# A change to a kernel

A Trainium2 kernel in raw Bass. Each change is traced through the code before it is run; then its result is given, and at the end why.

## The inputs

From the reference program:

~~~python
D_MODEL = 1024
BATCH = 1
SEQ = 256
DEPTH = 1
HEAD_DIM = 64
N_HEADS_MOBA = 8
N_HEADS_SB = 8
MOBA_WIDTH = N_HEADS_MOBA * HEAD_DIM
SB_WIDTH = N_HEADS_SB * HEAD_DIM
N_BRANCHES = 2
IN_WIDTH = 3 * MOBA_WIDTH + 3 * SB_WIDTH + N_BRANCHES * D_MODEL
MOBA_BLOCK = 256
MOBA_TOPK = 3
MOBA_Q_CHUNK = 16
SB_Q_BLOCK = 128
D_FF = 2816
CONV_WIDTH = 3
REL_BUCKETS = 32
REL_MAX_DIST = 128
NORM_EPS = 1e-6
NEG_INF = -1e30
DEPTH_2 = 2
GRID_W = 64
CTX_LEN = 256
EPS = 1e-6
A_WIDTH = D_MODEL // 2
A_CONV_W = 31
B_GROUPS = 4
B_WIDTH = D_MODEL // 2
B_GROUP_DIM = B_WIDTH // B_GROUPS
C_WIDTH = D_MODEL // 2
C_CONV_W = 3
N_Q_HEADS = (D_MODEL // 2) // HEAD_DIM
N_KV_HEADS = max(N_Q_HEADS // 4, 1)
Q_GROUP = N_Q_HEADS // N_KV_HEADS
ATT_WIDTH = N_Q_HEADS * HEAD_DIM
KV_WIDTH = N_KV_HEADS * HEAD_DIM
WINDOW = 128
BLOCK = 128
ROPE_BASE = 10000.0
NEG_INF_2 = -1e30
EVEN_IN = 3 * A_WIDTH + 2 * B_WIDTH
EVEN_MIX = A_WIDTH + B_WIDTH
ODD_MIX = C_WIDTH + ATT_WIDTH
def setup_inputs(seed=0):
    out = dict(first_inputs(seed))
    for name, value in second_inputs(seed + 1).items():
        if name != "x":
            out[name + "_2"] = value
    return out
def setup_inputs(seed=0):
    import zlib
    import numpy as np
    out = dict(_drawn_inputs(seed))
    spreads = {}
    factors = {'b_conv': 4.628,
     'ctx_2': 16.248,
     'c_ctx_2': 7.575,
     'e_norm_2': 8.0,
     'e_b_mod_2': 5.238,
     'e_a_conv_b_2': 8.0,
     'e_a_ln_g_2': 8.0,
     'e_a_ln_b_2': 8.0,
     'e_a_pw_b_2': 8.0,
     'o_norm_2': 7.673,
     'o_b_mod_2': 3.637,
     'o_sink_2': 8.0,
     'final_norm_2': 8.43}
    for name, (base, spread) in spreads.items():
        noise = np.random.default_rng([zlib.crc32(name.encode()), seed]).standard_normal(out[name].shape)
        drawn = base * np.exp(spread * noise) if base else spread * noise
        out[name] = __import__('jax').numpy.asarray(drawn.astype(out[name].dtype))
    for name, factor in factors.items():
        out[name] = (out[name] * factor).astype(out[name].dtype)
    return out
~~~

## The kernel

This version passes the check below. Parts that the changes do not touch are left out, as marked.

~~~python
import numpy as np
from contextlib import ExitStack
import concourse.bass as bass
from concourse import mybir
F32 = mybir.dt.float32
F32R = mybir.dt.float32r
BF16 = mybir.dt.bfloat16
ALU = mybir.AluOpType
ACT = mybir.ActivationFunctionType
AX_X = mybir.AxisListType.X
P = 128
T = 256
D = 1024
KT = D // P
HD = 64
# ... lines 16 to 18 left out
RAW = 4
SPL = 3
EPS = 1e-6
NEG = -1e30
BIG = 3.0e38
QK = 0.125
LIN_QKV, LIN_GATE, LIN_BR, LIN_OUT, LIN_FFN = 0, 12, 20, 24, 28
LIN_EIN = LIN_FFN + 3 * FF_STEPS
LIN_PW = LIN_EIN + 10
LIN_EOUT = LIN_PW + 1
# ... lines 29 to 36 stand in the diff
ADA_SC_M, ADA_SH_M, ADA_GT_M, ADA_SH_F, ADA_SC_F, ADA_GT_F = 0, 4, 8, 12, 16, 20
E_SC, E_SH, E_GT, O_SC, O_SH, O_GT = 24, 28, 32, 36, 40, 44
CONV_W = 31
CONV_VECTOR = {2: [(0, 0, 13)], 3: [(0, 13, 25)], 4: [(0, 25, 31), (2, 0, 4)], 5: [(2, 4, 16)], 6: [(2, 16, 28)],
               7: [(2, 28, 31), (3, 0, 14)], 8: [(3, 14, 31)]}
CONV_SCALAR = {2: [(1, 0, 7)], 3: [(1, 7, 14)], 4: [(1, 14, 21)], 5: [(1, 21, 28)], 6: [(1, 28, 31), (3, 0, 6)],
               7: [(3, 6, 17)], 8: [(3, 17, 28)], 9: [(3, 28, 31)]}
PRODS = 3
def stream_order():
    order = [("lin", 0)] + [("mod", m) for m in range(MOD_FIRST)]
# ... lines 47 to 76 left out
VEC = {}
_at = 0
for _n, _s in VEC_SIZES:
    VEC[_n] = _at
    _at += _s
N_VEC = _at
C0 = {"ident": 0, "ones": 128}
# ... lines 84 to 89 left out
def build(nc, xs_d, cond_d, vec_d, rel_d, w_d, fw_d, c0_d, c1_d, c2_d, c3_d, diff_d, out_d):
    ctx = ExitStack()
    with ctx:
        def sb(name, shape, dt=F32):
            return ctx.enter_context(nc.sbuf_tensor(name, shape, dt))
        sems = {}
        def sem(name):
            if name not in sems:
                sems[name] = ctx.enter_context(nc.semaphore(name))
            return sems[name]
        raw = sb("raw", [P, RAW, CHUNK])
        w_hi = sb("w_hi", [P, SPL, CHUNK], F32R)
        w_lo = sb("w_lo", [P, SPL, CHUNK], F32R)
        h_hi = sb("h_hi", [P, KT, 2 * T], F32R)
        h_lo = sb("h_lo", [P, KT, 2 * T], F32R)
        g_hi = sb("g_hi", [P, 2, T], F32R)
        g_lo = sb("g_lo", [P, 2, T], F32R)
        xs = sb("xs", [P, KT, 2 * T])
        vec = sb("vec", [P, N_VEC])
        c0 = sb("c0", [P, N_C0])
        modv = sb("modv", [P, 4 * N_MOD])
        coef = sb("coef", [P, 48])
# ... lines 112 to 117 stand in the diff
        att = sb("att", [P, 7 * 384])
        rstd = sb("rstd", [P, 2 * T])
        bank = [ctx.enter_context(nc.psum_tensor(f"bank{i}", [P, 512], F32)) for i in range(4)]
        wide = ctx.enter_context(nc.psum_tensor("wide", [P, 4, 512], F32))
        proj = arena[:, 0:6144].rearrange("p (c n) -> p c n", n=512)
        gate = arena[:, 6144:10240]
        cond_ada = gate[:, 3072:4096]
        onehot = gate[0:33, 2048:2432]
        urow = gate[0:8, 2432:2816]
        norm_tmp = att[:, 0:2048].rearrange("p (k n) -> p k n", n=T)
# ... lines 128 to 130 left out
        trev = consts[:, 1152:1152 + TREV * T].rearrange("p (h n) -> p h n", n=T)
        anti8, tri8, all8 = (consts[:, P * i:P * (i + 1)] for i in range(3))
        past, bound = consts[:, 384:768], consts[:, 768:1152]
        prob, sb_t, sb_r, sb_e = (att[:, 384 * i:384 * (i + 1)] for i in range(4))
        pt = [att[:, 384 * 4:384 * 5], att[:, 384 * 5:384 * 6]]
        aw = att[:, 384 * 6:384 * 7]
# ... lines 137 to 140 left out
        cos_l = consts[:, 0:512].rearrange("p (l n) -> p l n", n=T)
        sin_l = consts[:, 512:1024].rearrange("p (l n) -> p l n", n=T)
        dft_d = att[:, 2048:2304]
        fw = consts[:, 1024:1536]
        fold = consts[:, 1024:2048].rearrange("p (g c n) -> p g c n", g=4, c=2)
# ... lines 146 to 153 left out
        four = [att[:, 0:512], att[:, 512:1024]]
        conv_prod = [att[:, 1024 + 512 * n:1536 + 512 * n] for n in range(PRODS)]
        q_raw = arena[:, 0:1024]
        q_rot = arena[:, 1024:2048].rearrange("p (t n) -> p t n", n=T)
        k_all = arena[:, 2048:2560]
        k_raw = arena[:, 2560:2816]
        v_tok = arena[:, 3072:3584].rearrange("p (t n) -> p t n", n=P)
        rot_tmp = arena[:, 3584:4608]
        ccx = arena[:, 4608:4608 + 4 * 258].rearrange("p (t n) -> p t n", n=258)
        cb = arena[:, 5696:6720].rearrange("p (t n) -> p t n", n=T)
        cg_ag = arena[:, 6720:8768].rearrange("p (t n) -> p t n", n=T)
# ... lines 165 to 172 stand in the diff
            return modv[:, mod_col(m, t, v):mod_col(m, t, v) + 1]
        def shift_col(base, k, v=0):
            return modc(base + k // 2, k % 2, v)
        def conv_part(t, k, engine):
            acc, src = conv[:, t, :].rearrange("p (s n) -> p s n", s=2), u_pad[:, t, :, k:k + T]
            if t == 3:
                s = 0 if engine == "vector" else 1
                acc, src = acc[:, s, :], src[:, s, :]
            return acc, src
        def mod_row(base, v):
            return modv[:, 4 * base:4 * base + 16].rearrange("p (k v) -> p k v", v=2)[:, :, v]
        class Steps:
            def __init__(self, eng, name):
                self.eng, self.sem, self.base, self.off = eng, sem(name), 0, 0
            def mark(self, ins):
                self.base += 1
                ins.then_inc(self.sem, 1)
            def value(self):
                return self.off + self.base
            def wait(self):
                self.eng.wait_ge(self.sem, self.value())
# ... lines 194 to 209 left out
        def _(sp):
            def load(r, slot, freed=None):
                if freed is not None:
                    sp.wait_ge(sem("lo_done" if freed[0] == "lin" else "mod_done"), freed[1] + 1)
                src = w_d[bass.ds(r, 1), :, :].rearrange("a p n -> (a p) n")
                sp.dma_start(raw[:, slot, :], src).then_inc(sem(f"arrived{slot}"), 16)
# ... lines 216 to 231 left out
            for half in range(2):
                sp.wait_ge(sem("last_done"), 4 * (half + 1))
                sp.dma_start(out_d[:, 4 * half:4 * half + 4, :], xs[:, 4 * half:4 * half + 4, 0:T]).then_inc(sem("stored"), 16)
            sp.wait_ge(sem("stored"), 32)
        @block.gpsimd
        def _(pool):
            pool.memset(zeros[:, :], 0.0).then_inc(sem("zeros_set"), 1)
            for h in range(NH):
                pool.wait_ge(sem("sb_ln"), h + 1)
                pool.wait_ge(sem("sb_relu"), h + 1)
                nc.gpsimd.tensor_tensor(sb_r, sb_r, sb_t, ALU.add).then_inc(sem("sb_sum"), 1)
# ... lines 243 to 273 left out
        def _(act):
# ... lines 275 to 279 left out
            act.dma_start(c0[:, :], c0_d).then_inc(sem("c0_loaded"), 16)
            act.dma_start(vec[:, :], vec_d).then_inc(sem("vec_loaded"), 16)
            def split(j, slot=None, rslot=None, arrived=None):
                if isinstance(j, int):
                    if j >= N_LIN:
                        return
                    r = RAW_OF_LIN[j]
                    slot, rslot, arrived = j % SPL, r % RAW, 16 * (r // RAW + 1)
                act.wait_ge(sem(f"arrived{rslot}"), arrived)
                if not isinstance(j, int) or j >= SPL:
                    act.wait_ge(sem("lin_done"), LIN_OPEN + j - (SPL - 1))
                nc.scalar.copy(w_hi[:, slot, :], raw[:, rslot, :]).then_inc(sem("hi_done"), 1)
# ... lines 292 to 311 left out
            def shift_hi(name):
                n, s, _, (sh, v), before = NORMS[name]
                for k in range(KT):
                    act.wait_ge(sem("normed"), before + k + 1)
                    nc.scalar.activation(h_hi[:, k, s * T:(s + 1) * T], norm_tmp[:, k, :], ACT.Identity,
                                         bias=shift_col(sh, k, v), scale=1.0).then_inc(sem("norm_hi"), 1)
# ... lines 318 to 344 left out
                    act.wait_ge(sem("lin_done"), LIN_OPEN + j + 1)
# ... lines 346 to 350 left out
            for h in range(NH + 1):
# ... lines 352 to 373 left out
                if h < NH:
                    act.wait_ge(sem("neg_max"), h + 1)
                    for qt, (a, b) in enumerate(((0, 128), (128, 384))):
                        nc.scalar.activation(prob[:, a:b], wide[:, 0, a:b], ACT.Exp, bias=small[:, 2 + qt:3 + qt], scale=QK,
                                             accum_out=small[:, 4 + qt:5 + qt]).then_inc(sem("exp_done"), 1)
# ... lines 379 to 393 left out
                    act.wait_ge(sem("lin_done"), LIN_OPEN + j + 1)
# ... lines 395 to 422 left out
            def conv_first(which, dst, c):
                for t in range(2):
                    tile = 2 * c + t + (22 if which else 0)
                    nc.scalar.activation(dst[:, t, :], bank[which][:, t * T:(t + 1) * T], ACT.Identity,
                                         bias=col("b_conv", tile), scale=col("w_conv", 88 + tile)).then_inc(sem("tap2"), 1)
            split(LIN_FFN + 2)
            act.wait_ge(sem("lin_done"), LIN_OPEN + LIN_FFN + 1)
            conv_first(0, cv, 0)
            split(LIN_FFN + 3)
            act.wait_ge(sem("lin_done"), LIN_OPEN + LIN_FFN + 2)
# ... lines 433 to 441 left out
                act.wait_ge(sem("lin_done"), LIN_OPEN + j + 1)
# ... lines 443 to 445 left out
                act.wait_ge(sem("lin_done"), LIN_OPEN + j + 2)
# ... lines 447 to 451 left out
                act.wait_ge(sem("lin_done"), LIN_OPEN + j + 3)
# ... lines 453 to 455 left out
            for k in range(KT):
                act.wait_ge(sem("ffn_down_evac"), k + 1)
                nc.scalar.activation(norm_tmp[:, k, :], xs[:, k, 0:T], ACT.Square).then_inc(sem("squares"), 1)
                nc.scalar.activation(gain_sq[:, k, :], xs[:, k, 0:T], ACT.Square,
                                     scale=col("g_final", k)).then_inc(sem("squares"), 1)
            act.wait_ge(sem("sumsq"), 4)
            nc.scalar.activation(rstd[:, 0:T], bank[2][:, 0:T], ACT.Ln, bias=EPS_AP,
                                 scale=1.0 / D).then_inc(sem("sumsq_read"), 1)
# ... lines 464 to 486 left out
            for i in range(10):
                split(LIN_EIN + i + 2)
                for t, k0, k1 in CONV_SCALAR.get(i, ()):
                    act.wait_ge(sem("glu_done"), 1 if t == 1 else 2)
                    act.wait_ge(sem("pads_set"), 2)
                    for k in range(k0, k1):
                        acc, src = conv_part(t, k, "scalar")
                        if k == 0:
                            nc.scalar.activation(acc, src, ACT.Identity, bias=col("a_conv_b", t),
                                                 scale=col("a_conv_w", t)).then_inc(sem("conv_opened"), 1)
# ... lines 497 to 501 left out
                        nc.scalar.activation(prod, src, ACT.Copy,
                                             scale=col("a_conv_w", 4 * k + t)).then_inc(sem("prod_ready"), 1)
                        n_prod += 1
                act.wait_ge(sem("lin_done"), LIN_OPEN + LIN_EIN + i + 1)
                src = chunk_banks(i)
                if i < 4 and i % 2 == 0:
                    ins = nc.scalar.copy(u_pad[:, i:i + 2, :, 15:15 + T], src.rearrange("p t (s n) -> p t s n", s=2))
                elif i < 4:
                    if i == 3:
                        act.wait_ge(sem("glu_done"), 1)
                    ins = nc.scalar.activation(glu, src, ACT.Sigmoid)
                elif i < 6:
                    ins = nc.scalar.copy(b_val[:, 2 * (i - 4):2 * (i - 4) + 2, :], src)
                else:
                    t = 2 * (i - 6)
                    ins = nc.scalar.activation(sgate[:, t:t + 2, :], src, ACT.Silu)
                ins.then_inc(sem("ein_evac"), 1)
# ... lines 519 to 529 left out
            me.wait()
            nc.scalar.activation(rstd[:, :], rstd[:, :], ACT.Exp, scale=-0.5).then_inc(sem("ln_rstd"), 1)
            preload(ACT.Silu)
            silu_at = []
            for t in range(5):
                if t < 4:
                    act.wait_ge(sem("ln_scaled"), t + 1)
                    me.mark(nc.scalar.activation(conv[:, t, :], conv[:, t, :], ACT.Silu, bias=col("ln_b", t),
                                                 scale=col("ln_g", t)))
                    silu_at.append(me.value())
                if t:
                    act.wait_ge(me.sem, silu_at[t - 1])
                    nc.scalar.copy(h_hi[:, t - 1, :], conv[:, t - 1, :]).then_inc(sem("u_hi"), 1)
            split(LIN_PW + 2)
            for t in range(4):
                act.wait_ge(sem("y_a"), t + 1)
                nc.scalar.copy(h_hi[:, 4 + t, :], ln_tmp[:, t, :]).then_inc(sem("y_hi"), 1)
            act.wait_ge(sem("lin_done"), LIN_OPEN + LIN_PW + 1)
            for t in range(4):
                act.wait_ge(sem("y_b"), t + 1)
                nc.scalar.copy(h_hi[:, t, :], y_b[:, t, :]).then_inc(sem("y_hi"), 1)
            act.wait_ge(sem("u_lo"), 4)
            act.dma_start(c3, c3_d).then_inc(sem("c3_loaded"), 16)
            for i in range(4):
                split(LIN_EOUT + i + 2)
# ... lines 555 to 557 left out
            rstd_of("odd_ctx")
            shift_hi("odd_x")
            shift_hi("odd_ctx")
            for i in range(3):
                j = LIN_OIN + i
                split(j + 2)
                act.wait_ge(sem("lin_done"), LIN_OPEN + j + 1)
                if i < 2:
                    nc.scalar.copy(q_raw[:, 512 * i:512 * (i + 1)], wide[:, i, :]).then_inc(sem("q_raw"), 1)
                else:
# ... lines 568 to 613 stand in the diff
        def _(dve):
            me = Steps(dve, "dve_steps")
            def mod(m, rslot, arrived, j, slot, both=None):
                if both is None:
                    both = E_SC <= m < O_GT
                    vecs = ((0, cond_ada),) if m < E_SC else ((0, cond[:, 0, :]), (1, cond[:, 1, :]))[:1 + both]
                else:
                    vecs = ((0, cond[:, 0, :]), (1, cond[:, 1, :])) if both else ((0, cond_ada),)
                dve.wait_ge(sem(f"arrived{rslot}"), arrived)
                if not isinstance(j, int) or j >= SPL:
                    dve.wait_ge(sem("lin_done"), LIN_OPEN + j - (SPL - 1))
                if not isinstance(m, int) or m:
                    dve.wait_ge(sem("mod_done"), m)
                for v, c in vecs:
                    if v:
                        me.mark(last)
                        me.wait()
                    for t in range(2):
                        last = nc.vector.scalar_tensor_tensor(
                            w_lo[:, slot, D * t:D * (t + 1)], raw[:, rslot, D * t:D * (t + 1)], 1.0, c, ALU.mult, ALU.mult,
                            accum_out=modv[:, bass.ds(4 * m + 2 * t + v, 1)])
# ... lines 635 to 644 left out
            def split(j, slot=None, rslot=None, mod_before=None, done=0):
                if isinstance(j, int):
                    if j >= N_LIN:
                        return
                    slot, rslot = j % SPL, RAW_OF_LIN[j] % RAW
                if isinstance(j, int):
                    for mod_before in mods_before(j)[done:]:
                        mod_static(mod_before, j)
                    mod_before = (mods_before(j) or [None])[-1]
                if mod_before is not None:
                    dve.wait_ge(sem("mod_done"), mod_before + 1)
                dve.wait_ge(sem("hi_done"), j + 1)
                nc.vector.tensor_tensor(w_lo[:, slot, :], raw[:, rslot, :], w_hi[:, slot, :].bitcast(F32),
                                        ALU.subtract).then_inc(sem("lo_done"), 1)
            def coefficients(at, gain, scale_cols):
                nc.vector.scalar_tensor_tensor(coef[:, at:at + 8], scale_cols, 1.0, vec[:, VEC[gain]:VEC[gain] + 8],
                                               ALU.add, ALU.mult).then_inc(sem("coef_ready"), 1)
            batches = []
            def mod_bias(m0, m1):
# ... lines 664 to 666 left out
                dst, bias = modv[:, a:b], vec[:, VEC["mod_bias"] + a:VEC["mod_bias"] + b]
                if one:
                    dst, bias = (z.rearrange("p (c v) -> p c v", v=2)[:, :, 0] for z in (dst, bias))
                nc.vector.tensor_tensor(dst, dst, bias, ALU.add).then_inc(sem("mod_biased"), 1)
# ... lines 671 to 747 left out
            for i in range(4):
                split(LIN_BR + i + 2)
                n, two = i // 2, i % 2
                dve.wait_ge(sem("lin_done"), LIN_OPEN + LIN_BR + i + 1)
                if i == 0:
                    dve.wait_ge(sem("gates_ready"), 1)
                src = wide[:, 2 * two:2 * two + 2, :].rearrange("p b n -> p (b n)")
# ... lines 755 to 770 left out
                dve.wait_ge(sem("lin_done"), LIN_OPEN + LIN_OUT + i + 1)
# ... lines 772 to 776 left out
            def conv_taps(which, dst, c):
# ... lines 778 to 783 left out
                for t in range(2):
                    tile = 2 * c + t + (22 if which else 0)
                    ins = nc.vector.scalar_tensor_tensor(dst[:, t, 2:T], bank[which][:, t * T:(t + 1) * T - 2],
# ... lines 787 to 818 left out
                        dve.wait_ge(sem("lin_done"), LIN_OPEN + LIN_EIN)
# ... lines 820 to 830 left out
            for i in range(10):
# ... lines 832 to 841 left out
                for t, k0, k1 in CONV_VECTOR.get(i, ()):
                    dve.wait_ge(sem("glu_done"), 1 if t == 0 else 2)
                    dve.wait_ge(sem("pads_set"), 2)
                    for k in range(k0, k1):
                        acc, src = conv_part(t, k, "vector")
                        if k == 0:
                            ins = nc.vector.tensor_scalar(acc, src, col("a_conv_w", t), col("a_conv_b", t), ALU.mult, ALU.add)
                        else:
                            dve.wait_ge(sem("conv_tap"), taps)
                            ins = nc.vector.scalar_tensor_tensor(acc, src, col("a_conv_w", 4 * k + t), acc, ALU.mult, ALU.add)
                        ins.then_inc(sem("conv_tap"), 1)
                        taps += 1
            dve.wait_ge(sem("ln_sum"), 1)
            for t in range(4):
                nc.vector.scalar_tensor_tensor(conv[:, t, :], bank[2][:, :], -1.0 / 512, conv[:, t, :],
                                               ALU.mult, ALU.add).then_inc(sem("centered"), 1)
            dve.wait_ge(sem("ln_rstd"), 1)
            for t in range(6):
                if t < 4:
                    nc.vector.tensor_tensor(conv[:, t, :], conv[:, t, :], rstd[:, :], ALU.mult).then_inc(sem("ln_scaled"), 1)
                if t >= 2:
                    dve.wait_ge(sem("u_hi"), t - 1)
                    nc.vector.tensor_tensor(h_lo[:, t - 2, :], conv[:, t - 2, :], h_hi[:, t - 2, :].bitcast(F32),
                                            ALU.subtract).then_inc(sem("u_lo"), 1)
            for t in range(4):
                if t < 3:
                    dve.wait_ge(sem("pw_tile"), t + 1)
                else:
                    dve.wait_ge(sem("lin_done"), LIN_OPEN + LIN_PW + 1)
                nc.vector.scalar_tensor_tensor(ln_tmp[:, t, :], wide[:, t, :], col("pw_b", t), sgate[:, t, :],
                                               ALU.add, ALU.mult).then_inc(sem("y_a"), 1)
                dve.wait_ge(sem("y_hi"), t + 1)
                nc.vector.tensor_tensor(h_lo[:, 4 + t, :], ln_tmp[:, t, :], h_hi[:, 4 + t, :].bitcast(F32),
                                        ALU.subtract).then_inc(sem("y_lo"), 1)
            for t in range(4):
                dve.wait_ge(sem("y_hi"), 5 + t)
                nc.vector.tensor_tensor(h_lo[:, t, :], y_b[:, t, :], h_hi[:, t, :].bitcast(F32),
                                        ALU.subtract).then_inc(sem("y_lo"), 1)
            split(LIN_PW + 2)
            for i in range(4):
                split(LIN_EOUT + i + 2)
                dve.wait_ge(sem("lin_done"), LIN_OPEN + LIN_EOUT + i + 1)
                for t in range(2):
                    for s in range(2):
                        k = 2 * i + t
                        c = slice(s * T, (s + 1) * T)
                        if i == 0 and t == 0 and s == 0:
                            dve.wait_ge(sem("final_scaled"), KT)
                        nc.vector.scalar_tensor_tensor(xs[:, k, c], wide[:, 2 * (i % 2) + t, c], shift_col(E_GT, k, s),
                                                       xs[:, k, c], ALU.mult, ALU.add).then_inc(sem("eout_evac"), 1)
# ... lines 892 to 896 left out
            for i in range(3):
                split(LIN_OIN + i + 2)
            neg_sink = small[:, 8:16]
            me.mark(nc.vector.tensor_scalar(neg_sink, vec[:, VEC["sink"]:VEC["sink"] + 8], -1.0, None, ALU.mult))
            me.mark(nc.vector.memset(ccx[:, :, 0:1], 0.0))
            me.mark(nc.vector.memset(ccx[:, :, T + 1:T + 2], 0.0))
            dve.wait_ge(sem("q_raw"), 3)
            dve.wait_ge(sem("rot_done"), 1)
            for half in range(2):
                for n in range(2):
                    a = slice(512 * half + T * n, 512 * half + T * (n + 1))
                    me.mark(nc.vector.tensor_tensor(rot_tmp[:, a], bank[half][:, T * n:T * (n + 1)], rope_sin, ALU.mult))
                    me.mark(nc.vector.tensor_tensor(q_raw[:, a], q_raw[:, a], rope_cos, ALU.mult))
            me.wait()
            nc.vector.tensor_tensor(q_rot.rearrange("p t n -> p (t n)"), q_raw, rot_tmp, ALU.add).then_inc(sem("roped"), 1)
            me.mark(nc.vector.tensor_tensor(k_raw, k_raw, rope_cos, ALU.mult))
            dve.wait_ge(sem("roped"), 1)
# ... lines 914 to 945 stand in the diff
                    me.wait()
                    for k in (1, 2):
                        for t in range(4):
# ... lines 949 to 970 stand in the diff
                    nc.vector.scalar_tensor_tensor(xs[:, k, 0:T], bank[i % 2][:, t * T:(t + 1) * T], shift_col(O_GT, k),
                                                   xs[:, k, 0:T], ALU.mult, ALU.add).then_inc(sem("oout_evac"), 1)
            dve.wait_ge(sem("rstd_ready"), 7)
            for k in range(KT):
                nc.vector.scalar_tensor_tensor(xs[:, k, 0:T], xs[:, k, 0:T], col("final_norm", k), rstd[:, 0:T],
                                               ALU.mult, ALU.mult).then_inc(sem("last_done"), 1)
        @block.tensor
        def _(pe):
            mm = nc.tensor.matmul
            ident, ones = c0[:, 0:P], c0[:, P:2 * P]
            def triple(out, w, x, start, stop, skip=False):
                for n, (a, b) in enumerate(((0, 0), (0, 1), (1, 0))):
                    last = mm(out, w[a], x[b], start=start and n == 0, stop=stop and n == 2, skip_group_check=skip)
                return last
            def whl(slot, a, n):
                return w_hi[:, slot, a:a + n], w_lo[:, slot, a:a + n]
            def hhl(k, a, n):
                return h_hi[:, k, a:a + n], h_lo[:, k, a:a + n]
            def features(j, slot, outs, a, n, order=None, ready=None):
                pe.wait_ge(sem("lo_done"), j + 1)
                order = order or [(k, k) for k in range(KT)]
                for m in range(2):
                    for i, (k, hk) in enumerate(order):
                        if ready and m == 0:
                            ready(hk)
                        last = triple(outs[m], whl(slot, 256 * k + P * m, P), hhl(hk, a, n), i == 0, i == KT - 1)
                last.then_inc(sem("lin_done"), 1)
            def tokens(j, slot, outs, a):
                pe.wait_ge(sem("lo_done"), j + 1)
# ... lines 1000 to 1002 left out
                last.then_inc(sem("lin_done"), 1)
            def halves(b):
                return b[:, 0:T], b[:, T:2 * T]
            def sum_squares(name):
# ... lines 1007 to 1009 left out
                for k in range(KT):
                    pe.wait_ge(sem("squares"), squares_before(n) + k + 1)
                    last = mm(bank[2 + s][:, s * T:(s + 1) * T], ones, square_tmp(name)[:, k, :], start=(k == 0), stop=(k == KT - 1))
                    if n == 0 and k == 0:
                        last.then_inc(sem("lin_done"), LIN_OPEN)
# ... lines 1015 to 1019 left out
            mm(bank[3][0:8, 0:384], rel[:, :], onehot, start=True, stop=True).then_inc(sem("bias_row"), 1)
            pe.wait_ge(sem("c0_loaded"), 16)
# ... lines 1022 to 1033 left out
            def q_of(h, branch, a, b):
                t, p0 = h // 2, HD * (h % 2)
                return proj[p0:p0 + HD, 6 * branch + t // 2, (t % 2) * T + a:(t % 2) * T + b]
            def k_of(h, branch, a, b):
                t, p0 = h // 2, HD * (h % 2)
# ... lines 1039 to 1041 left out
            def weighted_values(h):
# ... lines 1043 to 1046 left out
                p0 = HD * (h % 2)
# ... lines 1048 to 1096 left out
                pe.wait_ge(sem("lo_done"), j + 1)
# ... lines 1098 to 1107 left out
                last.then_inc(sem("lin_done"), 1)
            pe.wait_ge(sem("gate_evac"), 8)
            for i in range(4):
# ... lines 1111 to 1113 left out
                features(j, j % SPL, halves(bank[i % 2]), 0, T,
                         ready=None if i else lambda k: pe.wait_ge(sem("mixed_lo"), k // 4 + 1))
# ... lines 1116 to 1120 left out
                pe.wait_ge(sem("lo_done"), j + 1)
# ... lines 1122 to 1126 left out
                last.then_inc(sem("lin_done"), 1)
# ... lines 1128 to 1138 left out
            pe.wait_ge(sem("lo_done"), j + 1)
# ... lines 1140 to 1175 left out
            for i in range(10):
# ... lines 1177 to 1182 left out
                else:
                    pe.wait_ge(sem("lo_done"), j + 1)
# ... lines 1185 to 1191 left out
                    last.then_inc(sem("lin_done"), 1)
# ... lines 1193 to 1209 left out
            pe.wait_ge(sem("lo_done"), LIN_PW + 1)
            pe.wait_ge(sem("ein_evac"), 10)
            for m in range(4):
# ... lines 1213 to 1216 left out
                last.then_inc(sem("pw_tile" if m < 3 else "lin_done"), 1)
            for i in range(4):
# ... lines 1219 to 1222 left out
                features(j, j % SPL, (wide[:, b, :], wide[:, b + 1, :]), 0, 2 * T, [(k, (k + 4) % KT) for k in range(KT)],
                         None if i else lambda hk: pe.wait_ge(sem("y_lo"), (hk + 4) % KT + 1))
# ... lines 1225 to 1230 left out
            pe.wait_ge(sem("lo_done"), j + 1)
            for s in range(2):
                for k in range(KT):
                    if s:
                        tile_ready("odd_ctx")(k)
                    triple(wide[:, 2, s * T:(s + 1) * T], whl(j % SPL, 256 * k, P), hhl(k, s * T, T), k == 0, k == KT - 1)
                for tt in range(2 * s, 2 * s + 2):
                    for k in range(KT):
                        last = triple(wide[:, 3, tt * P:(tt + 1) * P], hhl(k, tt * P, P), whl(j % SPL, 256 * k + P, P),
                                      k == 0, k == KT - 1)
            last.then_inc(sem("lin_done"), 1)
            pe.wait_ge(sem("q_raw"), 3)
            pe.wait_ge(sem("rstd_ready"), 6)
            pe.wait_ge(sem("c3_loaded"), 16)
            mm(bank[0][:, :], swap, q_raw[:, 0:512], start=True, stop=True)
            mm(bank[1][:, :], swap, q_raw[:, 512:1024], start=True, stop=True)
            mm(bank[2][:, 0:T], swap, k_raw, start=True, stop=True).then_inc(sem("rot_done"), 1)
            def odd_part(c, m):
                j = LIN_OIN + 3 + c
                if m == 0:
                    pe.wait_ge(sem("lo_done"), j + 1)
                    n = c - 2
                    if n >= 0:
                        if n < 4 and n % 2:
                            pe.wait_ge(sem("ccx_done"), n // 2 + 1)
                        else:
                            pe.wait_ge(sem("oin_evac"), n // 2 + 1 if n < 4 else n - 1)
                for k in range(KT):
                    last = triple(wide[:, c % 2, m * T:(m + 1) * T], whl(j % SPL, 256 * k + P * m, P), hhl(k, 0, T),
# ... lines 1260 to 1309 stand in the diff
    i, j = np.meshgrid(np.arange(P), np.arange(P), indexing="ij")
    c0 = np.concatenate([np.eye(P), np.ones((P, P))], 1).astype(f)
    c1 = np.zeros((P, N_C1), f)
    c1[:, 0:128] = 8.0 * (i + j == P - 1)
    c1[:, 128:256] = -8.0 * (i >= j)
    c1[:, 256:384] = -8.0
    past = np.concatenate([i < j, np.ones((P, P), bool), i < j], 1)
    c1[:, 384:768] = past
    c1[:, 768:1152] = np.where(past, BIG, NEG)
# ... lines 1319 to 1329 left out
    scale = 1.0 / np.sqrt(T * P)
    cos_l = (np.cos(ang) * scale).reshape(2, P, T).transpose(1, 0, 2).reshape(P, 512)
    sin_l = (-np.sin(ang) * scale).reshape(2, P, T).transpose(1, 0, 2).reshape(P, 512)
# ... lines 1333 to 1336 left out
    inv = np.power(f(10000.0), -np.arange(16, dtype=f) / f(16)).astype(f)
# ... lines 1338 to 1343 left out
    band = np.concatenate([np.where(j <= i, 0.0, 8 * NEG), np.where(j >= i, 0.0, 8 * NEG)], 1)
# ... lines 1345 to 1364 left out
def kernel(**inputs):
# ... lines 1366 to 1394 left out
    cb, cc, cxx, cg = (k8(oi[:, 512 * i:512 * (i + 1)]) for i in range(4))
# ... lines 1396 to 1410 left out
    bias = [ba[D:2 * D], ba[:D], ba[2 * D:3 * D], ba[3 * D:4 * D], ba[4 * D:5 * D], ba[5 * D:]]
    for b in (a["e_b_mod_2"][0], a["o_b_mod_2"][0]):
        bias += [b[D:2 * D], b[:D], b[2 * D:]]
    bias = np.repeat(tiles(np.concatenate(bias)), 2, axis=1)
    sink = np.broadcast_to(a["o_sink_2"][0][None, :], (P, 8))
    vec = np.concatenate([bias, tiles(a["g_mix"][0]), tiles(a["g_ffn"][0]), tiles(a["g_final"]),
# ... lines 1417 to 1422 left out
    c0, c1, c2, c3 = shape_constants()
# ... lines 1424 to 1433 left out
~~~

## The check

Each version is built for the chip and then run in the instruction-level simulator with its race detector on. The run must end, and the outputs must be finite and agree with the reference within bounds. A version can fail by a data race, a semaphore race, a deadlock, NaN or inf, wrong values, a read of memory that it has not written, or a refusal by the build. The simulator fills memory that was never written with NaN and refuses most reads of bytes that still belong to an earlier tile.

## Change 1, to the kernel above

~~~diff
--- before.py
+++ after.py
@@ -29,8 +29,7 @@
 LIN_OIN = LIN_EOUT + 4
 LIN_OOUT = LIN_OIN + 13
 N_LIN = LIN_OOUT + 4
-OIN_PARTS = {u: [(u, 0), (u, 1)] if u < 4 else [(4 + (u - 4) // 2, u % 2)] for u in range(16)}
-OIN_CHUNK = {u: parts[-1][0] for u, parts in OIN_PARTS.items() if parts[-1][1] == 1}
+W_PAIRS = 8
 MOD_FIRST = 8
 N_MOD = 48
 LIN_OPEN = 1
@@ -112,6 +111,7 @@
         small = sb("small", [P, 64])
         zeros = sb("zeros", [P, 512], BF16)
         rel = sb("rel", [33, 8])
+        mask16 = sb("mask16", [P, 3 * P], BF16)
         consts = sb("consts", [P, 2048])
         cond = sb("cond", [P, 2, D])
         arena = sb("arena", [P, 10496])
@@ -165,8 +165,9 @@
         y_c = arena[:, 0:1024].rearrange("p (t n) -> p t n", n=T)
         c3 = arena[:, 9472:9472 + N_C3]
         rope_cos, rope_sin, swap, band = c3[:, 0:256], c3[:, 256:512], c3[:, 512:640], c3[:, 640:896]
-        w_prob = [att[:, 0:512], att[:, 512:1024]]
-        w_pt = [att[:, 1024:1536], att[:, 1536:2048]]
+        w_prob = [[att[:, 1024 * n + 512 * b:1024 * n + 512 * (b + 1)] for b in range(2)] for n in range(2)]
+        w_pt = [[consts[:, 1024 * n + 512 * b:1024 * n + 512 * (b + 1)] for b in range(2)] for n in range(2)]
+        ident16, band16 = mask16[:, 0:P], mask16[:, P:3 * P]
         def col(name, i):
             return vec[:, bass.ds(VEC[name] + i, 1)]
         def modc(m, t, v=0):
@@ -568,46 +569,58 @@
                     nc.scalar.copy(k_raw, wide[:, 2, 0:T]).then_inc(sem("q_raw"), 1)
                     nc.scalar.copy(k_all[:, T:2 * T], wide[:, 2, T:2 * T]).then_inc(sem("kv_evac"), 1)
                     nc.scalar.copy(v_tok, wide[:, 3, :].rearrange("p (t n) -> p t n", n=P)).then_inc(sem("kv_evac"), 1)
-            def window_pt(u):
-                act.wait_ge(sem("wt_done"), u + 1)
-                if u >= 2:
-                    act.wait_ge(sem("wpv_done"), u - 1)
-                nc.scalar.copy(w_pt[u % 2], bank[2 + u % 2][:, :]).then_inc(sem("wpt_ready"), 1)
-            for u in range(18):
-                c = OIN_CHUNK.get(u)
-                if c is not None:
-                    split(LIN_OIN + 3 + c + 2)
-                if u < 16:
-                    act.wait_ge(sem("wneg_max"), u + 1)
-                    if u >= 2:
-                        act.wait_ge(sem("wt_done"), u - 1)
-                    nb = small[:, 16 + u:17 + u]
-                    nc.scalar.activation(w_prob[u % 2], bank[u % 2][:, :], ACT.Exp, bias=nb, scale=QK,
-                                         accum_out=small[:, 32 + 2 * (u % 2):33 + 2 * (u % 2)]).then_inc(sem("wexp"), 1)
-                    t, b = (u // 2) % 4, u // 8
-                    nc.scalar.activation(small[:, 33 + 2 * (u % 2):34 + 2 * (u % 2)], nb, ACT.Exp, scale=1.0,
-                                         bias=col("sink", t + 4 * b)).then_inc(sem("wexp"), 1)
-                if c is not None:
-                    act.wait_ge(sem("lin_done"), LIN_OPEN + LIN_OIN + 3 + c + 1)
-                    src = wide[:, c % 2, :].rearrange("p (t n) -> p t n", n=T)
-                    if c < 4 and c % 2 == 0:
-                        nc.scalar.copy(ccx[:, c:c + 2, 1:1 + T], src).then_inc(sem("oin_evac"), 1)
-                    elif c in (4, 5):
-                        nc.scalar.copy(cb[:, 2 * c - 8:2 * c - 6, :], src).then_inc(sem("oin_evac"), 1)
-                    elif c >= 6:
-                        nc.scalar.copy(cg_ag[:, 2 * (c - 6):2 * (c - 6) + 2, :], src).then_inc(sem("oin_evac"), 1)
-                if 1 <= u < 17:
-                    window_pt(u - 1)
-            act.wait_ge(sem("oin_evac"), 8)
-            for half in range(2):
-                g = cg_ag[:, 4 * half:4 * half + 4, :]
-                nc.scalar.activation(g, g, ACT.Silu).then_inc(sem("silu_gates"), 1)
+            act.wait_ge(sem("c0_loaded"), 16)
+            nc.scalar.copy(ident16, c0[:, C0["ident"]:C0["ident"] + P]).then_inc(sem("mask16_set"), 1)
+            act.wait_ge(sem("c3_loaded"), 16)
+            nc.scalar.copy(band16, band).then_inc(sem("mask16_set"), 1)
+            def window_pt(p):
+                for b in range(2):
+                    act.wait_ge(sem("wt_done"), 2 * p + b + 1)
+                    if p >= 2:
+                        act.wait_ge(sem("wpv_done"), p - 1)
+                    nc.scalar.copy(w_pt[p % 2][b], bank[2 + b][:, :]).then_inc(sem("wpt_ready"), 1)
+            def oin_evac(c):
+                act.wait_ge(sem("lin_done"), LIN_OPEN + LIN_OIN + 3 + c + 1)
+                src = wide[:, c % 2, :].rearrange("p (t n) -> p t n", n=T)
+                if c < 4:
+                    ins = nc.scalar.copy(ccx[:, c:c + 2, 1:1 + T], src)
+                elif c < 6:
+                    ins = nc.scalar.copy(cb[:, 2 * c - 8:2 * c - 6, :], src)
+                elif c < 8:
+                    ins = nc.scalar.copy(cg_ag[:, 2 * (c - 6):2 * (c - 6) + 2, :], src)
+                else:
+                    ins = nc.scalar.activation(cg_ag[:, 2 * (c - 6):2 * (c - 6) + 2, :], src, ACT.Silu)
+                ins.then_inc(sem("oin_evac"), 1)
+            split(LIN_OIN + 3 + 2)
+            oin_evac(0)
+            for p in range(W_PAIRS):
+                split(LIN_OIN + 4 + p + 2)
+                act.wait_ge(sem("wneg_max"), p + 1)
+                if p >= 2:
+                    act.wait_ge(sem("wt_done"), 2 * (p - 1))
+                for b in range(2):
+                    v = 2 * p + b
+                    nc.scalar.activation(w_prob[p % 2][b], bank[b][:, :], ACT.Exp, bias=small[:, 16 + v:17 + v], scale=QK,
+                                         accum_out=small[:, 32 + b:33 + b]).then_inc(sem("wexp"), 1)
+                nc.scalar.activation(small[:, 34:36], small[:, 38:40], ACT.Exp).then_inc(sem("wexp"), 1)
+                if p:
+                    window_pt(p - 1)
+                if p == W_PAIRS - 1:
+                    act.wait_ge(sem("oin_evac"), 6)
+                    nc.scalar.activation(cg_ag[:, 0:4, :], cg_ag[:, 0:4, :], ACT.Silu).then_inc(sem("silu_gates"), 1)
+                if p + 1 not in (1, 3):
+                    oin_evac(p + 1)
+            window_pt(W_PAIRS - 1)
             act.wait_ge(sem("y_c"), 1)
             nc.scalar.copy(h_hi[:, 0:4, 0:T], y_c).then_inc(sem("yo_hi"), 1)
-            act.wait_ge(sem("y_d"), 1)
-            nc.scalar.copy(h_hi[:, 4:8, 0:T], rot_tmp.rearrange("p (t n) -> p t n", n=T)).then_inc(sem("yo_hi"), 1)
-            for i in range(4):
-                split(LIN_OOUT + i + 2)
+            split(LIN_OOUT + 2)
+            oin_evac(9)
+            for half in range(2):
+                act.wait_ge(sem("y_d"), half + 1)
+                nc.scalar.copy(h_hi[:, 4 + 2 * half:6 + 2 * half, 0:T],
+                               rot_tmp[:, 512 * half:512 * (half + 1)].rearrange("p (t n) -> p t n", n=T)
+                               ).then_inc(sem("yo_hi"), 1)
+            split(LIN_OOUT + 3)
             squares("last", lambda k: [("oout_evac", k + 1)])
             rstd_of("last")
         @block.vector
@@ -914,32 +927,39 @@
             me.mark(nc.vector.tensor_tensor(rot_tmp[:, 0:T], bank[2][:, 0:T], rope_sin, ALU.mult))
             me.wait()
             nc.vector.tensor_tensor(k_all[:, 0:T], k_raw, rot_tmp[:, 0:T], ALU.add).then_inc(sem("roped"), 1)
-            for u in range(16):
-                c = OIN_CHUNK.get(u)
-                h = (u // 2) % 4 + 4 * (u // 8)
-                dve.wait_ge(sem("ws_done"), u + 1)
-                me.mark(nc.vector.reduce_max(small[:, 60:61], bank[u % 2][:, :], AX_X, negate=True))
+            sinks = vec[:, VEC["sink"]:VEC["sink"] + 8].rearrange("p (b t) -> p t b", b=2)
+            neg_sinks = neg_sink.rearrange("p (b t) -> p t b", b=2)
+            split(LIN_OIN + 3 + 2)
+            for p in range(W_PAIRS):
+                t = p // 2
+                dve.wait_ge(sem("ws_done"), p + 1)
+                for b in range(2):
+                    me.mark(nc.vector.reduce_max(small[:, 60 + b:61 + b], bank[b][:, :], AX_X, negate=True))
                 me.wait()
-                nc.vector.tensor_scalar(small[:, 16 + u:17 + u], small[:, 60:61], QK, neg_sink[:, h:h + 1],
-                                        ALU.mult, ALU.min).then_inc(sem("wneg_max"), 1)
-                if c is not None:
-                    split(LIN_OIN + 3 + c + 2)
-                if c in (1, 3):
+                nb = small[:, 16 + 2 * p:18 + 2 * p]
+                me.mark(nc.vector.scalar_tensor_tensor(nb, small[:, 60:62], QK, neg_sinks[:, t, :], ALU.mult, ALU.min))
+                me.wait()
+                if p:
+                    dve.wait_ge(sem("wexp"), 3 * p)
+                nc.vector.tensor_tensor(small[:, 38:40], nb, sinks[:, t, :], ALU.add).then_inc(sem("wneg_max"), 1)
+                split(LIN_OIN + 4 + p + 2)
+                if p in (0, 2):
+                    c = p + 1
                     dve.wait_ge(sem("lin_done"), LIN_OPEN + LIN_OIN + 3 + c + 1)
                     dve.wait_ge(sem("oin_evac"), c // 2 + 1)
                     dst = ccx[:, c - 1:c + 1, 1:1 + T]
                     nc.vector.tensor_tensor(dst, dst, wide[:, 1, :].rearrange("p (t n) -> p t n", n=T),
                                             ALU.mult).then_inc(sem("ccx_done"), 1)
-                dve.wait_ge(sem("wexp"), 2 * u + 2)
-                s2 = small[:, 32 + 2 * (u % 2):34 + 2 * (u % 2)]
-                den = small[:, 36:37]
-                me.mark(nc.vector.tensor_tensor(den, s2[:, 0:1], s2[:, 1:2], ALU.add))
+                dve.wait_ge(sem("wexp"), 3 * p + 3)
+                den, inv = small[:, 56:58], small[:, 36:38]
+                me.mark(nc.vector.tensor_tensor(den, small[:, 32:34], small[:, 34:36], ALU.add))
                 me.wait()
-                me.mark(nc.vector.reciprocal(small[:, 37:38], den))
+                me.mark(nc.vector.reciprocal(inv, den))
                 me.wait()
-                nc.vector.tensor_scalar(w_prob[u % 2], w_prob[u % 2], small[:, 37:38], None,
-                                        ALU.mult).then_inc(sem("wprob_ready"), 1)
-                if u == 9:
+                for b in range(2):
+                    nc.vector.tensor_scalar(w_prob[p % 2][b], w_prob[p % 2][b], inv[:, b:b + 1], None,
+                                            ALU.mult).then_inc(sem("wprob_ready"), 1)
+                if p == 5:
                     dve.wait_ge(sem("ccx_done"), 2)
                     for t in range(4):
                         me.mark(nc.vector.tensor_scalar(y_c[:, t, :], ccx[:, t, 0:T], col("o_conv", t), None, ALU.mult))
@@ -949,22 +969,31 @@
                             me.mark(nc.vector.scalar_tensor_tensor(y_c[:, t, :], ccx[:, t, k:k + T], col("o_conv", 4 * k + t),
                                                                    y_c[:, t, :], ALU.mult, ALU.add))
                         me.wait()
+                if p == 6:
                     dve.wait_ge(sem("oin_evac"), 4)
                     me.mark(nc.vector.tensor_tensor(y_c, y_c, cb, ALU.mult))
             dve.wait_ge(sem("silu_gates"), 1)
             me.wait()
             nc.vector.tensor_tensor(y_c, y_c, cg_ag[:, 0:4, :], ALU.mult).then_inc(sem("y_c"), 1)
-            dve.wait_ge(sem("silu_gates"), 2)
-            dve.wait_ge(sem("wpv_done"), 16)
-            nc.vector.tensor_tensor(rot_tmp, wide[:, 2:4, :].rearrange("p b n -> p (b n)"),
-                                    cg_ag[:, 4:8, :].rearrange("p t n -> p (t n)"), ALU.mult).then_inc(sem("y_d"), 1)
-            for half, src in ((0, y_c), (1, rot_tmp.rearrange("p (t n) -> p t n", n=T))):
-                dve.wait_ge(sem("yo_hi"), half + 1)
-                nc.vector.tensor_tensor(h_lo[:, 4 * half:4 * half + 4, 0:T], src,
-                                        h_hi[:, 4 * half:4 * half + 4, 0:T].bitcast(F32), ALU.subtract).then_inc(sem("yo_lo"), 1)
+            split(LIN_OOUT + 2)
+            dve.wait_ge(sem("yo_hi"), 1)
+            nc.vector.tensor_tensor(h_lo[:, 0:4, 0:T], y_c, h_hi[:, 0:4, 0:T].bitcast(F32), ALU.subtract).then_inc(sem("yo_lo"), 1)
+            for half in range(2):
+                dve.wait_ge(sem("oin_evac"), 7 + half)
+                dve.wait_ge(sem("wpv_done"), 4 if half == 0 else 8)
+                yd = rot_tmp[:, 512 * half:512 * (half + 1)]
+                nc.vector.tensor_tensor(yd, wide[:, 2 + half, :],
+                                        cg_ag[:, 4 + 2 * half:6 + 2 * half, :].rearrange("p t n -> p (t n)"),
+                                        ALU.mult).then_inc(sem("y_d"), 1)
+            for half in range(2):
+                dve.wait_ge(sem("yo_hi"), half + 2)
+                nc.vector.tensor_tensor(h_lo[:, 4 + 2 * half:6 + 2 * half, 0:T],
+                                        rot_tmp[:, 512 * half:512 * (half + 1)].rearrange("p (t n) -> p t n", n=T),
+                                        h_hi[:, 4 + 2 * half:6 + 2 * half, 0:T].bitcast(F32),
+                                        ALU.subtract).then_inc(sem("yo_lo"), 1)
+            split(LIN_OOUT + 3)
             mod_bias(44, 48)
             for i in range(4):
-                split(LIN_OOUT + i + 2)
                 dve.wait_ge(sem("lin_done"), LIN_OPEN + LIN_OOUT + i + 1)
                 for t in range(2):
                     k = 2 * i + t
@@ -1260,50 +1289,78 @@
                                   k == 0, k == KT - 1)
                 if m:
                     last.then_inc(sem("lin_done"), 1)
-            for c, m in OIN_PARTS[0]:
-                odd_part(c, m)
+            for m in range(2):
+                odd_part(0, m)
             pe.wait_ge(sem("roped"), 2)
             pe.wait_ge(sem("kv_evac"), 2)
-            def unit(u):
-                return (u // 2) % 4, u // 8, u % 2
-            for u in range(18):
-                if u < 16:
-                    t, b, qt = unit(u)
-                    p0 = HD * b
-                    if u >= 2:
-                        pe.wait_ge(sem("wexp"), 2 * (u - 1) - 1)
-                    keys = slice(P, 2 * P) if qt == 0 else slice(0, P)
-                    mm(bank[u % 2][:, :], q_rot[p0:p0 + HD, t, qt * P:(qt + 1) * P], k_all[p0:p0 + HD, :],
-                       start=True, stop=False)
-                    mm(bank[u % 2][:, keys], ident, band[:, qt * P:(qt + 1) * P], start=False,
-                       stop=True).then_inc(sem("ws_done"), 1)
-                if u:
-                    for c, m in OIN_PARTS.get(u, ()):
-                        odd_part(c, m)
-                if 1 <= u < 17:
-                    v = u - 1
-                    pe.wait_ge(sem("wprob_ready"), v + 1)
-                    if v >= 2:
-                        pe.wait_ge(sem("wpt_ready"), v - 1)
+            pe.wait_ge(sem("mask16_set"), 2)
+            def window_scores(p):
+                t, qt = p // 2, p % 2
+                if p:
+                    pe.wait_ge(sem("wexp"), 3 * p - 1)
+                q = slice(qt * P, (qt + 1) * P)
+                keys = slice(P, 2 * P) if qt == 0 else slice(0, P)
+                for half in range(2):
+                    c = slice(T * half, T * (half + 1))
+                    for b in range(2):
+                        r = slice(HD * b, HD * (b + 1))
+                        mm(bank[b][:, c], q_rot[r, t, q], k_all[r, c], start=(half == 0), stop=False, skip_group_check=True)
+                for b in range(2):
+                    last = mm(bank[b][:, keys], ident16, band16[:, q], start=False, stop=True, skip_group_check=True)
+                last.then_inc(sem("ws_done"), 1)
+            def window_transposes(p):
+                for b in range(2):
+                    pe.wait_ge(sem("wprob_ready"), 2 * p + b + 1)
+                    if p:
+                        pe.wait_ge(sem("wpt_ready"), 2 * (p - 1) + b + 1)
                     for k in range(4):
-                        last = nc.tensor.transpose(bank[2 + v % 2][:, k * P:(k + 1) * P],
-                                                   w_prob[v % 2][:, k * P:(k + 1) * P], ident)
+                        last = nc.tensor.transpose(bank[2 + b][:, k * P:(k + 1) * P],
+                                                   w_prob[p % 2][b][:, k * P:(k + 1) * P], ident)
                     last.then_inc(sem("wt_done"), 1)
-                if u >= 2:
-                    v = u - 2
-                    t, b, qt = unit(v)
-                    pe.wait_ge(sem("wpt_ready"), v + 1)
-                    out = wide[HD * b:HD * (b + 1), 2 + t // 2, (t % 2) * T + qt * P:(t % 2) * T + (qt + 1) * P]
-                    for k in range(4):
-                        last = mm(out, v_tok[:, k, HD * b:HD * (b + 1)], w_pt[v % 2][:, k * P:(k + 1) * P],
+            def window_values(p):
+                t, qt = p // 2, p % 2
+                pe.wait_ge(sem("wpt_ready"), 2 * p + 2)
+                c = slice((t % 2) * T + qt * P, (t % 2) * T + (qt + 1) * P)
+                for k in range(4):
+                    for b in range(2):
+                        r = slice(HD * b, HD * (b + 1))
+                        last = mm(wide[r, 2 + t // 2, c], v_tok[:, k, r], w_pt[p % 2][b][:, k * P:(k + 1) * P],
                                   start=(k == 0), stop=(k == 3))
-                    last.then_inc(sem("wpv_done"), 1)
-            for i in range(4):
+                last.then_inc(sem("wpv_done"), 1)
+            for p in range(W_PAIRS):
+                window_scores(p)
+                for m in range(2):
+                    odd_part(p + 1, m)
+                if p:
+                    window_transposes(p - 1)
+                if p >= 2:
+                    window_values(p - 2)
+            window_transposes(W_PAIRS - 1)
+            window_values(W_PAIRS - 2)
+            for m in range(2):
+                odd_part(W_PAIRS + 1, m)
+            window_values(W_PAIRS - 1)
+            def oout_half(i, half, m, first):
                 j = LIN_OOUT + i
-                if i >= 2:
-                    pe.wait_ge(sem("oout_evac"), 2 * (i - 1))
-                features(j, j % SPL, halves(bank[i % 2]), 0, T,
-                         ready=None if i else lambda k: pe.wait_ge(sem("yo_lo"), k // 4 + 1))
+                for k in range(4 * half, 4 * half + 4):
+                    if i == 0 and m == 0 and k >= 4 and k % 2 == 0:
+                        pe.wait_ge(sem("yo_lo"), k // 2)
+                    last = triple(halves(bank[i % 2])[m], whl(j % SPL, 256 * k + P * m, P), hhl(k, 0, T),
+                                  first and k == 0, k == KT - 1, skip=True)
+                return last
+            pe.wait_ge(sem("yo_lo"), 1)
+            for i in range(2):
+                pe.wait_ge(sem("lo_done"), LIN_OOUT + i + 1)
+                for m in range(2):
+                    oout_half(i, 0, m, m == 0)
+            for i in range(2):
+                for m in range(2):
+                    last = oout_half(i, 1, m, False)
+                last.then_inc(sem("lin_done"), 1)
+            for i in range(2, 4):
+                j = LIN_OOUT + i
+                pe.wait_ge(sem("oout_evac"), 2 * (i - 1))
+                features(j, j % SPL, halves(bank[i % 2]), 0, T)
             sum_squares("last")
 def shape_constants():
     f = np.float32
~~~

### Trace

1. The hunks, in order.
 - Constants: the two OIN tables go and `W_PAIRS = 8` arrives.
 - Buffers: `mask16` [P, 384] BF16 is added.
 - Views: `w_prob` is four views over att 0:2048, `w_pt` four over consts 0:2048; `ident16` and `band16` are added.
 - Scalar queue: mask copies, `window_pt`, `oin_evac`, a pair loop, and the output-projection tail. Weight splits move; semaphores are mask16_set, wexp, wpt_ready, oin_evac, silu_gates, yo_hi, hi_done.
 - Vector queue: pair statistics in `small`, the ccx product, the normalisation, y_c and y_d, and moved splits; wneg_max, ccx_done, wprob_ready, y_d, yo_lo, lo_done.
 - Tensor queue: paired scores in banks 0 and 1, transposes in banks 2 and 3, values in `wide` 2 and 3, and a split output projection.

2. Who writes the masks? `nc.scalar.copy(ident16, ...)` follows a c0_loaded wait, and `nc.scalar.copy(band16, band)` follows `act.wait_ge(sem("c3_loaded"), 16)`. The tensor queue waits `mask16_set` >= 2 before its first score. The value -8e30 is finite in BF16. Both writes precede the read.

3. Scores, p=0. `start=(half == 0)` on columns 0:256 clears the bits of the whole bank. Half 1 has no start, so it finds clear bits on 256:512 and overwrites. The mask matmul then accumulates. The Trainium skill's PSUM page says `first_mm` clears bits over the bank and leaves the data; half 1 has no start and writes other columns, so half 0 survives with its bits set. For p=1 the wait is wexp >= 2, which is both bank reads of p=0; for p=7 it is 20 = 3·6+2. The banks are free when rewritten.

4. Pair statistics. wexp rises by 3 per pair. The vector queue waits 3p before rewriting `small[:, 38:40]`, which covers the sink exponential of p-1. It waits 3p+3 before reading 32:36. Accumulators 32:34 of pair p are written after wneg_max p+1, an increment that follows the p-1 sum, which `me.wait()` had already closed. Columns 16+2p reach at most 31, clear of 32.

5. `w_prob` and `w_pt` reuse. Pair 2 waits wt_done >= 2, the two groups of transposes of pair 0; pair 7 waits 12, those of pair 5. `window_pt(2)` waits wpv_done >= 1, the values of pair 0. Transposes of pair p wait wpt_ready 2(p-1)+b+1 before rewriting bank 2+b. The counts agree with the two slots.

6. Projection bank counts. The scalar queue evacuates c = 0, 2, 4, 5, 6, 7, 8, 9, giving oin_evac 1 to 8. `odd_part` waits: c=2 for 1, c=4 for 2, c=6 for 3 (c=4), c=7 for 4 (c=5), c=8 for 5 (c=6), c=9 for 6 (c=7). c=3 and c=5 wait ccx_done 1 and 2, issued by the vector queue at p=0 and p=2. The gate activation at p=7 waits 6, reached at p=6. No circular wait lies here.

7. Values. `wide[r, 2 + t // 2, c]` for b=0 and b=1 write partitions 0:64 and 64:128, so they use different quadrants and each start clears its own. `y_d` half 0 waits wpv_done >= 4, which is every write of `wide` 2. Half 1 waits 8. The two pieces do not meet.

8. Does every weight chunk still get a split? `LIN_OOUT = LIN_OIN + 13`. The earlier three-trip loop splits LIN_OIN+2, +3, +4. Next comes `split(LIN_OIN + 3 + 2)`, which is +5. In the loop `split(LIN_OIN + 4 + p + 2)` is +6 at p=0, +9 at p=3 and +13 at p=7. So the last trip reaches LIN_OOUT+0. The tail has `split(LIN_OOUT + 2)` and `split(LIN_OOUT + 3)`, which are +15 and +16. Chunk +14, LIN_OOUT+1, appears on neither queue. The old code split LIN_OIN+3+c+2 for c=0..9, ending at +14, then began its final loop at LIN_OOUT+2.

9. What does the gap do to the counters? Each scalar split adds one to hi_done, and the vector split of chunk j waits `dve.wait_ge(sem("hi_done"), j + 1)`. After chunk LIN_OOUT+0 hi_done is LIN_OOUT+1. The scalar `split(LIN_OOUT + 2)` waits lin_done >= LIN_OPEN+LIN_OOUT, which `odd_part(9)` supplies, and makes hi_done LIN_OOUT+2. The vector `split(LIN_OOUT + 2)` asks for LIN_OOUT+3, one more than has been given.

10. Can a later scalar split supply it? After that split the scalar queue runs `oin_evac(9)` and then `act.wait_ge(sem("y_d"), half + 1)` with half=0. y_d is incremented only by the vector queue, after its own `split(LIN_OOUT + 2)`. So the scalar queue stops at y_d >= 1 while the vector queue stops at hi_done >= LIN_OOUT+3; the scalar `split(LIN_OOUT + 3)` lies behind that wait. The tensor queue stops at `pe.wait_ge(sem("yo_lo"), 1)`, whose increment also lies behind the vector split. The stores wait last_done and never start.

11. Could unprinted lines supply the missing count? Scalar `split` serves every call and ends in one increment of hi_done, and the passing code's calls run one per chunk against the threshold j+1, so one call means one increment. Unprinted lines before this region ran in the passing code with the same count at LIN_OIN+4. The old calls covered +5 to +14 contiguously; the new ones skip +14. Even if the tensor queue got that far, `pe.wait_ge(sem("lo_done"), LIN_OOUT + i + 1)` for i=1 would use weights never split.

12. Before that point nothing found in steps 2 to 7 fails: the masks, banks, statistics and reused slots are each closed by a wait. The missing split stops three queues on every schedule. The forecast is a hang near the end of the window attention, with the vector queue waiting on hi_done and the scalar queue on y_d.

Verdict before the run: it deadlocks (chance of passing: 3 in 100).

### Result

The version failed with a data race.

~~~text
RaceCondition: Single-core race (core 0)
WRITE(h_hi) without proper synchronization with prior op READ(h_hi) which is PE instruction #4829, but this WRITE is only synchronized with PE instructions through #4794.
Prior Instruction I-7032 :  PE Matmult out=[dt.float32@wide_set+768:[[2048, 128], [1, 256]]] in=[dt.float32r@h_hi_set:[[4096, 128], [1, 256]], dt.float32r@w_lo_set+2176:[[6144, 128], [1, 128]]] start_tensor_calc=False stop_tensor_calc=False tile_size=(128, 128) tile_position=(0, 0) 
Current Instruction I-1698 : ACT TensorCopy wait:S[y_c]>=1 out=[dt.float32r@h_hi_set:[[4096, 128], [512, 4], [1, 256]]] in=[dt.float32@arena_set:[[10496, 128], [1, 1024]]]  update:S[yo_hi]++1
~~~

## Trying a fix

The scalar copy of `y_c` into `h_hi[:, 0:4, 0:T]` is ordered only through PE #4794, the last transpose of pair 7, by `wt_done` in `window_pt`. Eight value matmuls and 24 of `odd_part(9, 0)` follow; #4829 is the third of `odd_part(9, 1)`, still reading `h_hi`. The old `oin_evac` >= 8 wait covered chunk 9; change 1 put the copy before `oin_evac(9)`. That call must precede the copy: its `lin_done` wait counts every projection read, and `yo_hi` passes this order to the vector queue's `h_lo` write. Behind the race lies the gap of steps 8 to 10: `LIN_OOUT + 1` is never split. Both queues need that split before `LIN_OOUT + 2`; the scalar one fits before `oin_evac(9)`, since `oin_evac(8)` has already waited for its slot's last reader.

~~~diff
--- before.py
+++ after.py
@@ -612,8 +612,9 @@
                     oin_evac(p + 1)
             window_pt(W_PAIRS - 1)
+            split(LIN_OOUT + 1)
+            oin_evac(9)
             act.wait_ge(sem("y_c"), 1)
             nc.scalar.copy(h_hi[:, 0:4, 0:T], y_c).then_inc(sem("yo_hi"), 1)
             split(LIN_OOUT + 2)
-            oin_evac(9)
             for half in range(2):
                 act.wait_ge(sem("y_d"), half + 1)
@@ -976,4 +977,5 @@
             me.wait()
             nc.vector.tensor_tensor(y_c, y_c, cg_ag[:, 0:4, :], ALU.mult).then_inc(sem("y_c"), 1)
+            split(LIN_OOUT + 1)
             split(LIN_OOUT + 2)
             dve.wait_ge(sem("yo_hi"), 1)
~~~

Chunk 9 needs `oin_evac` >= 6 and pair 7's transposes, all supplied before the moved call, so no cycle arises. Both queues now split every chunk in order, and `y_d` no longer stands between the vector `split(LIN_OOUT + 2)` and its increment. The remaining risk is the tail, which has not run yet: `mod_bias(44, 48)` now directly precedes the reads of its columns, and its protection likely rests on left-out lines. Chance of passing: 82 in 100.

The patched version passed the check.

The message shows that the copy has to follow chunk 9's reads, and the pass shows that the two hunks together cure the race and complete the splits; neither was run alone, nor the patched version on a chip. Calling `split(LIN_OOUT + 2)` before the copy would also order it, through that split's `lin_done` wait, so `oin_evac(9)` itself did not have to precede the copy. The forecast's doubt about `mod_bias(44, 48)` was a guess at left-out lines.

## Why change 1 failed

An operand buffer that another engine reads may be rewritten only when the write is ordered after its last reader, by a wait that counts that reader or through other waits; a wait for the new data's producer does not by itself give that order. The code and the message give this rule. Before the change, evacuation of the last chunk came first on the same queue. By the Trainium skill's architecture page, engines run in parallel and unsynchronised access to the same memory is a real hazard, so a chip could project from overwritten operands.

The trace in hindsight. No step visited `h_hi`. Step 1 names the scalar queue's output-projection tail without the `h_hi` copies in it, and step 12 says nothing found earlier fails, which covers only places that were visited. Steps 9 and 10 took up the scalar queue's tail at `split(LIN_OOUT + 2)`, past the copy. Step 9 even noted that this split's `lin_done` wait is supplied by `odd_part(9)`, without asking what ran before it. The removed line `act.wait_ge(sem("oin_evac"), 8)`, above the old copy, was the clue.

The missing chunk in steps 8 to 11 is a true second fault by the printed counts. No run showed the hang, because the copy precedes that split and the race ended the run. The patched version calls `split(LIN_OOUT + 1)` on both queues.

To carry over. When a change reorders a queue, check that every write into a reused operand buffer is still ordered after the last read of its old contents, directly or through other waits. List every reused buffer before ranking a later hang first.
